# A change to a kernel

A Trainium2 kernel in raw Bass. Each change is traced through the code before it is run; then its result is given, and at the end why.

## The inputs

From the reference program:

~~~python
D_MODEL = 1024
BATCH = 1
SEQ = 1024
DEPTH = 1
CHUNK = 64
D_MIX = D_MODEL
D_A = D_MIX // 2
H_A = 4
C_A = D_A // H_A
MIX_BLOCK = 128
D_B = D_MIX - D_A
HEAD_DIM = 64
H_B = D_B // HEAD_DIM
KV_B = 2
GQA = H_B // KV_B
WINDOW = 128
WIN_CHUNKS = WINDOW // CHUNK
N_BUCKETS = 32
MAX_DISTANCE = 128
IN_WIDTH = 2 * D_A + D_B + 2 * KV_B * HEAD_DIM
D_FF = -(-8 * D_MODEL // (3 * 256)) * 256
EPS = 1e-6
NEG = -1e30
kernel_name = "hybrid_sgu_swa_sink_t5_trunk"
_drawn_inputs = setup_inputs
def setup_inputs(seed: int = 0) -> dict:
    key = jax.random.key(seed)
    ks = jax.random.split(key, 18)
    f32 = jnp.float32
    nrm = lambda k, shape, s: jax.random.normal(k, shape, f32) * s
    return {
        "x": nrm(ks[0], (BATCH, SEQ, D_MODEL), 1.0),
        "mix_norm_g": 1.0 + nrm(ks[1], (DEPTH, D_MODEL), 0.05),
        "w_in": nrm(ks[2], (DEPTH, D_MODEL, IN_WIDTH), D_MODEL ** -0.5),
        "sgu_ln_g": 1.0 + nrm(ks[3], (DEPTH, D_A), 0.05),
        "sgu_ln_b": nrm(ks[4], (DEPTH, D_A), 0.02),
        "sgu_w": nrm(ks[5], (DEPTH, H_A, MIX_BLOCK, MIX_BLOCK), MIX_BLOCK ** -0.5),
        "sgu_b": 1.0 + nrm(ks[6], (DEPTH, H_A, MIX_BLOCK), 0.1),
        "sinks": nrm(ks[7], (DEPTH, H_B), 0.5),
        "rel_bias": nrm(ks[8], (N_BUCKETS, H_B), 0.5),
        "group_norm_g": 1.0 + nrm(ks[9], (DEPTH, D_MIX), 0.05),
        "w_out": nrm(ks[10], (DEPTH, D_MIX, D_MODEL), D_MIX ** -0.5),
        "ffn_norm_g": 1.0 + nrm(ks[11], (DEPTH, D_MODEL), 0.05),
        "w_gate": nrm(ks[12], (DEPTH, D_MODEL, D_FF), D_MODEL ** -0.5),
        "w_up": nrm(ks[13], (DEPTH, D_MODEL, D_FF), D_MODEL ** -0.5),
        "w_down": nrm(ks[14], (DEPTH, D_FF, D_MODEL), D_FF ** -0.5),
        "final_norm_g": 1.0 + nrm(ks[15], (D_MODEL,), 0.05),
    }
def setup_inputs(seed=0):
    import zlib
    import numpy as np
    out = dict(_drawn_inputs(seed))
    spreads = {}
    factors = {'sgu_ln_g': 11.454, 'sgu_ln_b': 27.865, 'sinks': 46.696, 'sgu_b': 3.105}
    for name, (base, spread) in spreads.items():
        noise = np.random.default_rng([zlib.crc32(name.encode()), seed]).standard_normal(out[name].shape)
        drawn = base * np.exp(spread * noise) if base else spread * noise
        out[name] = __import__('jax').numpy.asarray(drawn.astype(out[name].dtype))
    for name, factor in factors.items():
        out[name] = (out[name] * factor).astype(out[name].dtype)
    return out
~~~

## The kernel

This version passes the check below. Parts that the changes do not touch are left out, as marked.

~~~python
import concourse.bass as bass
from concourse import mybir
from contextlib import ExitStack
def bucket_runs(chunk, window, n_buckets, max_distance):
    nb = n_buckets // 2
    exact = nb // 2
    assert max_distance == exact * 2 ** ((nb - exact) // 2)
    def bucket(rel):
        n = abs(rel)
        far = n if n < exact else min(exact + (n * n // (exact * exact)).bit_length() - 1, nb - 1)
        return (nb if rel > 0 else 0) + far
    runs = []
    for at, rel in enumerate(range(1 - window, chunk)):
        if runs and runs[-1][0] == bucket(rel):
            runs[-1][2] = at + 1
        else:
            runs.append([bucket(rel), at, at + 1])
    return runs
def hybrid_trunk_layer(nc, x, xT, mix_gT, w_in, sgu_ln_g, sgu_ln_b, sgu_w, sgu_b, sinks, rel_bias,
                       group_norm_g, w_out, ffn_norm_g, w_gate, w_up, w_down, final_norm_g, out):
    F32, F32R = mybir.dt.float32, mybir.dt.float32r
    ALU, ACT, AX = mybir.AluOpType, mybir.ActivationFunctionType, mybir.AxisListType
    P = 128
    ROWS, D = x.shape
    T = ROWS // P
    K = D // P
    DA = sgu_ln_g.shape[0]
    HA = sgu_w.shape[0]
    NBUCK, HB = rel_bias.shape
    DH = (D - DA) // HB
    KV = 2
    G = HB // KV
    CH = 64
    NCH = ROWS // CH
    WIN = 2 * CH
    KW = CH + P
    FT = w_gate.shape[1] // P
    IT = FT // 2
    HALF = ROWS // 2
    EPS, NEG = 1e-6, -1e30
    SCALE = DH ** -0.5
    C = 512
    HT = T // 2
    assert T == 8 and K == 8 and HA == 4 and G == 4 and D == 2 * C and DA == C
    BASE = -(-(nc.sbuf_usable_end - nc.sbuf_bytes_remaining) // 64) * 64
    def at(name, kb, shape, dtype=F32):
        n = 4
        for s in shape[1:]:
            n *= s
        offset = BASE + int(kb * 1024)
        assert offset + n <= nc.sbuf_usable_end, name
        return nc.alloc_sbuf_tensor_at(name, shape, dtype, offset=offset)
# ... lines 53 to 73 left out
    NV = K + 2 * HA
# ... lines 75 to 78 left out
    S = at("S", 8, [P, KV, 2, 2, WIN])
# ... lines 80 to 91 left out
    QT = HT
# ... lines 93 to 97 left out
    COMBO_RAW = {"T1": T14_raw[:, :, 0], "T4": T14_raw[:, :, 1], "T2": T23_raw[:, :, 0], "T3": T23_raw[:, :, 1], "B22": B22_raw[:]}
    COMBO_LO = {"T1": T14_lo[:, :, 0], "T4": T14_lo[:, :, 1], "T2": T23_lo[:, :, 0], "T3": T23_lo[:, :, 1], "B22": B22_lo[:]}
    COMBO_HI = {n: at(n + "_hi", a, [P, QT, 4, P], F32R)[:] for n, a in (("T2", 8), ("T1", 16), ("T3", 32), ("T4", 40), ("B22", 48))}
    COMBO_HI.update(B11=B11[:, :, 0], B21=B21[:, :, 0])
    COMBO_LO.update(B11=B11[:, :, 1], B21=B21[:, :, 1])
    LO_AT = {"P1": (168, 172), "P2": (176, 180), "P3": (184, 186), "P4": (88, 92), "P5": (72, 76), "P6": (64, 68), "P7": (80, 84)}
    HI_AT = {"P1": (170, 174), "P2": (178, 182), "P3": (202, 204), "P4": (90, 94), "P5": (74, 78), "P6": (66, 70), "P7": (82, 86)}
# ... lines 105 to 114 left out
    WQ = C // 2
    wd = at("wd", 162, [P, 4, WQ])
    SLOTS_AT = (128, 136, 144, 152, 64, 72, 80, 112, 120, 88, 96, 104)
    NSLOT = len(SLOTS_AT)
# ... lines 119 to 124 left out
    Y = at("Y", 32, [P, T, D])
# ... lines 126 to 128 left out
    def cols(n):
        c0[0] += n
        assert c0[0] <= 256
        return small[:, c0[0] - n:c0[0]]
# ... lines 133 to 137 left out
    ssqB, msB, rB = cols(T), cols(T), cols(T)
# ... lines 139 to 145 left out
    bias_dram = nc.dram_tensor("bias_by_offset", [CH, HB, KW], F32, kind="Internal")
    x2_dram = nc.dram_tensor("x2_rows", [T, P, D], F32, kind="Internal")
    a_dram = {n: nc.dram_tensor(f"act_{n}", [IT, P, C], F32, kind="Internal") for n in ("A11", "A12", "A22", "S1", "S2", "S3", "S4")}
    wT_dram = nc.dram_tensor("w_down_T", [IT, 4, P, C], F32, kind="Internal")
# ... lines 150 to 157 left out
    COL = {"k": 2 * DA + HB * DH, "v": 2 * DA + HB * DH + KV * DH}
    ITEMS = ["k", "v", "u0", "u1", "u2", "u3", "A0", "A1", "A2", "q0", "A3", "q1", "q2", "q3"]
    SLOT = {"k": 0, "v": 1, "u0": 2, "u1": 3, "u2": 0, "u3": 1, "q0": 2, "q1": 3, "q2": 0, "q3": 1}
    UNITS = [(c, h) for c in ("k", "v", "u0", "u1", "u2", "u3") for h in range(2)]
    UNITS += [(f"q{t}", h) for h in range(2) for t in range(G)]
    FREE = {"u2": 2, "u3": 4, "q0": 6, "q1": 8, "q2": 10, "q3": 12}
    NI, NU0, NQ0, NQ1 = len(ITEMS), 4, 12, 16
    NU = len(UNITS)
    PR = ("P1", "P2", "P6", "P5", "P7", "P3", "P4")
    OPENS = ("P1", "P2", "P5")
    ROWS_OF = {"P1": "B11", "P2": "B21", "P3": "B22", "P4": "T4", "P5": "T1", "P6": "T2", "P7": "T3"}
    IDX = {(p, m): 2 * n + m for n, p in enumerate(PR) for m in range(2)}
    NP = 2 * len(PR)
    PREP = [[("P1", 0), ("P1", 1), ("P2", 0), ("P6", 0), ("P2", 1), ("P6", 1)] + [(p, m) for p in ("P5", "P4", "P7", "P3") for m in range(2)]]
    PREP += [[(p, m) for p in ("P1", "P2", "P6", "P4", "P5", "P7", "P3") for m in range(2)]] * (IT - 1)
    SUMS = [[(n, m) for n in order for m in range(2)] for order in [("S1", "S2", "S4", "S3")] + [("S1", "S2", "S3", "S4")] * (IT - 1)]
    WD_AT = [[0]] + [[2 * i - 1, 2 * i] for i in range(1, IT - 1)] + [[2 * IT - 3, 2 * IT - 2, 2 * IT - 1]]
    OUT = [(0, 0), (0, 1)] + [u for r in range(T - 1) for u in ((r + 1, 0), (r + 1, 1), (r, 2), (r, 3))] + [(T - 1, 2), (T - 1, 3)]
    def out_at(r, n):
        return OUT.index((r, n)) + 1
    H2_BANK = {(r, kh): 7 for r in range(T) for kh in range(2)}
    H2_BANK.update({(T - 2, 1): 2, (T - 1, 0): 0, (T - 1, 1): 1})
    COMBOS = ("T1", "T3", "B22", "T4")
    BANK_A = ((3, 4), (2, 7))
    BANK_B, BANK_C = (5, 6), (0, 1)
    DOWN_BANK = {"P1": (2, 7, 5, 6), "P2": (3, 4, 0, 1)}
    DOWN_BANK.update(P6=DOWN_BANK["P1"], P7=DOWN_BANK["P1"], P4=DOWN_BANK["P1"], P5=DOWN_BANK["P2"], P3=DOWN_BANK["P2"])
    DOWN_A = {"P1": "A11", "P2": "A12", "P3": "S4", "P4": "A22", "P5": "S1", "P6": "S2", "P7": "S3"}
    DOWN_T = {"P5": 1, "P6": 3, "P7": 0, "P4": 2}
    DOWN_W = {"P1": (0, 0), "P2": (1, 0), "P3": (1, 1)}
    DOWN_Y = {"P1": (0, 0), "P2": (0, 0), "P6": (0, 1), "P5": (HT, 1), "P7": (HT, 1), "P3": (0, 1), "P4": (HT, 0)}
    STEPS = [(p, j) for p in PR for j in range(IT)]
    NSTEP = len(STEPS)
    AHEAD = 5
    def bank(i, p, m):
        return BANK_A[i % 2][m] if p in ("P1", "P6", "P7", "P4") else BANK_B[m] if p == "P2" else BANK_C[m]
    def summed_at(i, n, m):
        return 8 * i + SUMS[i].index((n, m)) + 1
    def split_at(i, p, m):
        return NP * i + PREP[i].index((p, m)) + 1
    def done_at(i, p, m):
        return NP * i + IDX[p, m] + 1
    WARM = 15
    ROOT_BANK, MIX_BANK = (2, 7), (3, 6)
    STORES = [[slice(0, D)]] * (T - 1) + [[slice(0, C), slice(C, D)]]
    with ExitStack() as ctx:
        ps = ctx.enter_context(nc.psum_tensor("ps", [P, 8, C], F32))
        def sem(name):
            return ctx.enter_context(nc.semaphore(name))
# ... lines 207 to 216 left out
        LOADED = [16 if k == 0 else 32 for k in range(K)]
# ... lines 218 to 229 left out
        p_T, pT_ready, pv_done, ybraw_ready, yb_hi_ready, yb_ready, yb_squared, yb_summed, yb_halved, yb_T, yb_totalled, msB_ready, rB_ready = (
            sem(n) for n in ("p_T", "pT_ready", "pv_done", "ybraw_ready", "yb_hi_ready", "yb_ready", "yb_squared", "yb_summed", "yb_halved", "yb_T", "yb_totalled",
                             "msB_ready", "rB_ready"))
# ... lines 233 to 253 left out
        def _(sp):
            def x_load(r):
                if r >= 4:
                    sp.wait_ge(x_sq, r - 3)
                sp.dma_start(xs[r % 4][:], xt[r]).then_inc(x_in[r % 4], 16)
            def xT_load(h, k):
                if h:
                    sp.wait_ge(hT_hi_ready, k + 1)
                sp.dma_start(hT_raw[h][:, k, :], xT[h, k]).then_inc(block_in[k], 16)
# ... lines 263 to 278 left out
            for k in range(K):
                sp.dma_start(wv_raw[k // 2][:, k % 2, :], w_in_k[:, k, DA:2 * DA]).then_inc(block_in[k] if k else wv0_in, 16)
                xT_load(0, k)
            sp.dma_start(rel_rep[:].rearrange("p b h -> p (b h)"),
                         rel_bias.rearrange("b h -> (b h)").partition_broadcast(CH)).then_inc(rel_in, 16)
            sp.dma_start(vecs[0:HA, :], group_norm_g[0:DA].rearrange("(k p) -> k p", p=P)).then_inc(setup_in, 16)
            sp.dma_start(vecs[HA:K, :].rearrange("t (g d) -> t g d", g=KV),
                         group_norm_g[DA:D].rearrange("(g t d) -> t g d", g=KV, t=G)).then_inc(setup_in, 16)
            sp.dma_start(vecs[K:K + HA, :], sgu_ln_g.rearrange("(k p) -> k p", p=P)).then_inc(setup_in, 16)
            sp.dma_start(vecs[K + HA:NV, :], sgu_ln_b.rearrange("(k p) -> k p", p=P)).then_inc(setup_in, 16)
# ... lines 289 to 388 left out
            def wd_load(n):
                i, q = n // 2, n % 2
                if n:
                    sp.wait_ge(wd_out, 16 * n)
                for f in range(2):
                    src = w_down_f[2 * i + f].rearrange("p (h n) -> p h n", h=2)[:, :, q * WQ:(q + 1) * WQ]
                    sp.dma_start(wd[:, 2 * f:2 * f + 2, :], src).then_inc(wd_in, 16)
            def wd_store(n):
                i, q = n // 2, n % 2
                sp.wait_ge(wd_summed, 4 * n + 4)
                dst = wT_dram.ap()[i].rearrange("t p n -> p t n")[:, :, q * WQ:(q + 1) * WQ]
                sp.dma_start(dst, wd[:]).then_inc(wd_out, 16)
            def step_load(s):
                p, j = STEPS[s]
                n = s % NSLOT
                if s >= NSLOT:
                    sp.wait_ge(step_done, s - NSLOT + 1)
                sp.dma_start(ra[n][:], a_dram[DOWN_A[p]].ap()[j]).then_inc(step_in[n], 16)
                if p in DOWN_W:
                    f, h = DOWN_W[p]
                    src = w_down_f[2 * j + f][:, h * C:(h + 1) * C]
                else:
                    src = wT_dram.ap()[j, DOWN_T[p]]
                sp.dma_start(rb[n][:], src).then_inc(step_in[n], 16)
# ... lines 413 to 481 left out
        def _(pool):
# ... lines 483 to 485 left out
            nc.gpsimd.affine_select(out=ident[:], in_=ident[:], compare_op=ALU.not_equal, fill=1.0, base=0,
                                    pattern=[[-1, P]], channel_multiplier=1).then_inc(ident_ready, 1)
            def root(src, ms, dst, n, mse, done, value):
                nc.gpsimd.tensor_scalar(ms, src, 1.0 / n, EPS, ALU.mult, ALU.add).then_inc(mse, 1)
                pool.wait_ge(mse, value)
                nc.gpsimd.tensor_tensor(dst, ms, minus_half[:, 0:dst.shape[1]], ALU.pow).then_inc(done, 1)
            def x_roots(h):
                cs = slice(HT * h, HT * h + HT)
                pool.wait_ge(x_sq, HT * h + HT)
                root(ssq_x[:, cs], ms_x[:, cs], rstd_x[:, cs], D, x_mse, x_rstd, h + 1)
            def v_root(r):
                pool.wait_ge(v_stats, r + 1)
                nc.gpsimd.tensor_scalar(ms_v[:, r:r + 1], mv_v[:, 2 * r + 1:2 * r + 2], EPS, None, ALU.add).then_inc(v_mse, 1)
                pool.wait_ge(v_mse, r + 1)
                nc.gpsimd.tensor_tensor(rstd_v[:, r:r + 1], ms_v[:, r:r + 1], minus_half[:, 0:1], ALU.pow).then_inc(v_rstd, 1)
# ... lines 501 to 519 left out
            def w_sum(i, n, m):
                sub = nc.gpsimd.tensor_tensor
                if n == "S1":
                    pool.wait_ge(A2_in[m], 32 * (i + 1))
                    if i:
                        pool.wait_ge(prod_done, done_at(i - 1, "P5", m))
                    sub(w_r["P5", m][:], A21s[m][:], A22s[m][:], ALU.add).then_inc(w_summed, 1)
                elif n == "S2":
                    if i:
# ... lines 529 to 538 left out
                else:
                    pool.wait_ge(A12_in[m], 16 * (i + 2))
                    if i:
                        pool.wait_ge(prod_done, done_at(i - 1, "P3", m))
                    pool.wait_ge(w_summed, summed_at(i, "S2", m))
                    sub(w_r["P3", m][:], w_r["P2", m][:], w_r["P6", m][:], ALU.subtract).then_inc(w_summed, 1)
            def yb_sums(r):
                pool.wait_ge(yb_squared, r + 1)
                nc.gpsimd.tensor_tensor(yb_sq[:, 0:2], yb_sq[:, 0:2], yb_sq[:, 2:4], ALU.add).then_inc(yb_halved, 1)
                pool.wait_ge(yb_halved, r + 1)
                if r:
                    pool.wait_ge(yb_T, r)
                nc.gpsimd.tensor_tensor(yb_sum4[:], yb_sq[:, 0], yb_sq[:, 1], ALU.add).then_inc(yb_summed, 1)
            yb_sums(0)
            for r in range(T):
                pool.wait_ge(yb_totalled, r + 1)
                root(ssqB[:, r:r + 1], msB[:, r:r + 1], rB[:, r:r + 1], DA, msB_ready, rB_ready, r + 1)
                if r == T - 1:
                    pool.wait_ge(out_done, out_at(T - 1, 1))
                    for n, m in SUMS[0][:2]:
                        w_sum(0, n, m)
                if r >= 1:
                    pool.wait_ge(x2_sq, r)
                    root(ssq2[:, r - 1:r], ms2[:, r - 1:r], rstd2[:, r - 1:r], D, ms2_ready, rstd2_ready, r)
                if r + 1 < T:
                    yb_sums(r + 1)
            for n, m in SUMS[0][2:5]:
                w_sum(0, n, m)
            def wd_sums(q):
                n = 4 * q
                pool.wait_ge(wd_in, 32 * (q + 1))
                for d, x, y in ((1, 1, 0), (3, 3, 1), (2, 2, 3), (0, 3, 0)):
                    nc.gpsimd.tensor_tensor(wd[:, d, :], wd[:, x, :], wd[:, y, :], ALU.subtract).then_inc(wd_summed, 1)
                    n += 1
                    pool.wait_ge(wd_summed, n)
            def a_sums(i):
                pool.wait_ge(a_ready, 4 * i + 3)
                if i:
                    pool.wait_ge(A12_S_out, 80 * i)
                nc.gpsimd.tensor_tensor(Q1[:], U2[:], U5[:], ALU.add).then_inc(a_summed, 1)
                if i:
                    pool.wait_ge(A12_S_out, 80 * i)
# ... lines 581 to 588 left out
            pool.wait_ge(x2_sq, T)
            root(ssq2[:, T - 1:T], ms2[:, T - 1:T], rstd2[:, T - 1:T], D, ms2_ready, rstd2_ready, T)
            w_sum(0, *SUMS[0][5])
            pool.wait_ge(x2n_ready, T)
# ... lines 593 to 609 left out
            pool.wait_ge(half_sq, HT)
            nc.gpsimd.tensor_scalar(ms_h, ssq_h, 1.0 / D, EPS, ALU.mult, ALU.add).then_inc(half_mse, 1)
            pool.wait_ge(half_mse, 1)
            for r in range(HT, T):
                pool.wait_ge(ssq_ready, r + 1)
                nc.gpsimd.tensor_scalar(ms_f[:, r:r + 1], ssq_f[:, r:r + 1], 1.0 / D, ms_h[:, r - HT:r - HT + 1], ALU.mult, ALU.add).then_inc(fin_mse, 1)
                pool.wait_ge(fin_mse, r + 1)
                nc.gpsimd.tensor_tensor(rstd_f[:, r:r + 1], ms_f[:, r:r + 1], minus_half[:, 0:1], ALU.pow).then_inc(fin_rstd, 1)
        @block.tensor
        def _(pe):
            mm = nc.tensor.matmul
            def split_mm(dst, lhs, rhs, start, stop, onto=False):
                mm(dst, lhs[0], rhs[0], start=start, stop=False, skip_group_check=onto)
                mm(dst, lhs[0], rhs[1], start=False, stop=False, skip_group_check=onto)
                return mm(dst, lhs[1], rhs[0], start=False, stop=stop, skip_group_check=onto)
            def gate_block(h, k):
                pe.wait_ge(hT_ready, K * h + k + 1)
                if h == 0:
                    pe.wait_ge(wv_split, k + 1)
                for t in range(HT):
                    rows = slice(t * P, (t + 1) * P)
                    last = split_mm(ps[:, HT * h + t, :], (hT_hi[h][:, k, rows], hT_lo[h][:, k, rows]), (wv_hi[:, k], wv_lo[:, k]), k == 0, k == K - 1)
                    if k == K - 1:
                        last.then_inc(va_done, 1)
            def roots_T(h):
                pe.wait_ge(x_rstd, h + 1)
                pe.wait_ge(v_ready, HT * h + 3 + h)
                for t in range(HT):
                    r = HT * h + t
                    last = nc.tensor.transpose(ps[:, ROOT_BANK[h], t * P:(t + 1) * P], rstd_x[:, r:r + 1].to_broadcast([P, P]), ident[:])
                last.then_inc(rstd_T, 1)
# ... lines 641 to 671 left out
            def unit(j):
                c, half = UNITS[j]
                pe.wait_ge(item_split, ITEMS.index(c) + 1)
                if NU0 + 2 <= j < NQ0 + 2:
                    pe.wait_ge(ya_mul, j - 1 - NU0)
                elif j >= 2:
                    pe.wait_ge(unit_out, j - 1)
                s = SLOT[c]
                for k in range(K):
                    last = split_mm(ps[:, j % 2, :], (w_hi[s][:, k], w_lo[s][:, k]), (hT_hi[half][:, k], hT_lo[half][:, k]), k == 0, k == K - 1)
                last.then_inc(unit_done, 1)
            def spatial(m):
                h, half = m // 2, m % 2
                pe.wait_ge(vn_ready, T)
                if m >= 2:
                    pe.wait_ge(ya_mixed, m - 1)
                else:
                    pe.wait_ge(Bc_ready, 1)
                for t in range(HT):
                    last = mm(ps[:, MIX_BANK[m % 2], t * P:(t + 1) * P], vn[:, HT * half + t, h * P:(h + 1) * P], sgu_wT[:, h, :], start=True, stop=True)
                last.then_inc(mix_done, 1)
            def ya_totals():
                pe.wait_ge(ya_summed, 2 * HA - 2)
                for half in range(2):
                    for t in range(HT):
                        last = nc.tensor.transpose(ps[:, ROOT_BANK[half], t * P:(t + 1) * P], ya_raw[half][:, t * P:(t + 1) * P], ident[:])
                last.then_inc(ya_total, 1)
            def value_windows(w):
                if w in (0, 3):
                    pe.wait_ge(ya_mixed, 2 * HA)
                else:
                    pe.wait_ge(ya_summed, 2 * HA - 2)
                for c in range(4):
                    a = (4 * w + c) * CH
                    last = nc.tensor.transpose(ps[:, 3 + w, c * P:(c + 1) * P], vT[:, a:a + WIN], ident[:])
                last.then_inc(vwin_T, 1)
# ... lines 708 to 740 left out
            def probs_T(r, ci):
                pe.wait_ge(pn_ready, r + 1)
                if ci == 1:
                    pe.wait_ge(pT_ready, 2 * r + 1)
                for g in range(KV):
                    for tp in range(2):
                        last = nc.tensor.transpose(ps[:, 5, (2 * g + tp) * P:(2 * g + tp + 1) * P], S[:, g, ci, tp, :], ident[:])
                last.then_inc(p_T, 1)
            def values(r):
                pe.wait_ge(pT_ready, 2 * r + 2)
                if r:
                    pe.wait_ge(yb_totalled, r)
                for ci in range(2):
                    for g in range(KV):
                        last = mm(ps[g * DH:(g + 1) * DH, 6, ci * G * CH:(ci + 1) * G * CH], V2[:, 2 * r + ci, g, :], pT[:, ci, g * G * CH:(g + 1) * G * CH],
                                  start=True, stop=True)
                last.then_inc(pv_done, 1)
            def yb_rows(r):
                pe.wait_ge(yb_summed, r + 1)
                nc.tensor.transpose(ps[:, 6, 0:P], yb_sum4[:], ident[:]).then_inc(yb_T, 1)
            unit(NQ1)
            logits(0)
# ... lines 763 to 834 left out
            def product(i, p, m):
# ... lines 836 to 850 left out
                elif p == "P2":
# ... lines 852 to 855 left out
                    else:
                        pe.wait_ge(yb_totalled, T)
                elif p == "P6":
                    pe.wait_ge(copied, 6 * i + 1 + m)
# ... lines 860 to 883 left out
            def down_tile(s, n, start, stop):
                p, j = STEPS[s]
                rows = slice(n * P, (n + 1) * P)
                slot = s % NSLOT
                return split_mm(ps[:, DOWN_BANK[p][n], :], (ra_hi[slot][:, rows], ra_lo[slot][:, rows]), (rb_hi[slot][:], rb_lo[slot][:]), start, stop, p not in OPENS)
# ... lines 889 to 912 left out
        def _(act_e):
            actv = nc.scalar.activation
            def square(r):
                act_e.wait_ge(x_in[r % 4], 16 * (r // 4 + 1))
                actv(xs[r % 4][:], xs[r % 4][:], ACT.Square, accum_out=ssq_x[:, r:r + 1]).then_inc(x_sq, 1)
            def xT_block(h, k):
                act_e.wait_ge(block_in[k], LOADED[k] + 16 * h)
                actv(hT_hi[h][:, k, :], hT_raw[h][:, k, :], ACT.Copy).then_inc(hT_hi_ready, 1)
            def wv_block(k):
                if k == 0:
                    act_e.wait_ge(wv0_in, 32)
                else:
                    act_e.wait_ge(block_in[k], LOADED[k])
                actv(wv_hi[:, k, :], wv_raw[k // 2][:, k % 2, :], ACT.Copy, scale=mix_g[:, k:k + 1]).then_inc(wv_hi_ready, 1)
            def gated_rows(r):
                act_e.wait_ge(va_done, r + 1)
                act_e.wait_ge(x_rstd, r // HT + 1)
                if r >= 4:
                    act_e.wait_ge(vn_ready, r - 3)
                actv(v_sb[r % 4][:], ps[:, r, :], ACT.Gelu_apprx_tanh, scale=rstd_x[:, r:r + 1]).then_inc(v_ready, 1)
            ARRIVED = [0, 0]
            def item(c):
# ... lines 935 to 937 left out
                if c[0] == "A":
                    m = int(c[1])
                    if m == 0:
                        act_e.wait_ge(va_done, T)
                        act_e.wait_ge(gains_ready, 1)
                    actv(woA_hi[:, m, :], raw[n % 2][:], ACT.Copy, scale=grp_g[:, m:m + 1]).then_inc(item_hi, 1)
                else:
                    if c in FREE:
# ... lines 946 to 971 left out
            def roots_copy(h):
                act_e.wait_ge(rstd_T, h + 1)
                if h:
                    act_e.wait_ge(setup_T, 1)
                actv(roots[h][:], ps[:, ROOT_BANK[h], :], ACT.Copy).then_inc(roots_ready, 1)
            roots_copy(0)
            for r in range(HT, T):
                gated_rows(r)
            roots_copy(1)
            def u_gelu(m):
                act_e.wait_ge(unit_out, NU0 + m + 1)
                u = ps[:, (NU0 + m) % 2, :]
                actv(u, u, ACT.Gelu_apprx_tanh).then_inc(u_ready, 1)
            def ya_hi_rows(m):
                h, half = m // 2, m % 2
                act_e.wait_ge(ya_mul, m + 1)
                if m == 0:
                    act_e.wait_ge(bias_out, 16)
                actv(ya[:, HT * half:HT * half + HT, 0, h, :], ya_raw[m % 2][:].rearrange("p (t n) -> p t n", n=P), ACT.Copy).then_inc(ya_hi_ready, 1)
            def ya_square(m):
                h, half = m // 2, m % 2
                act_e.wait_ge(ya_ready, m + 1)
                dst = ps[:, 4 + half, :] if h == 0 else ya_raw[half][:]
                actv(dst, ya_raw[half][:], ACT.Square).then_inc(ya_squared, 1)
            item("u2")
            item("u3")
            NEXT = {0: ["A0"], 1: ["A1"], 2: ["A2"], 3: ["q0"], 4: ["A3"], 5: ["q1"], 7: ["q2"]}
# ... lines 999 to 1007 left out
            def probabilities(r):
                act_e.wait_ge(negm_ready, r + 1)
                for g in range(KV):
                    for ci in range(2):
                        for tp in range(2):
                            n = 4 * g + 2 * ci + tp
                            last = actv(S[:, g, ci, tp, :], S[:, g, ci, tp, :], ACT.Exp, bias=neg_m[:, n:n + 1], accum_out=den[:, n:n + 1])
                    if g == 0:
                        yield
                last.then_inc(p_ready, 1)
                act_e.wait_ge(sinkd_ready, r + 1)
                actv(sink_e, sink_d, ACT.Exp).then_inc(sinke_ready, 1)
                yield
            def probs_to_sbuf(r, ci):
                act_e.wait_ge(p_T, 2 * r + ci + 1)
                if r:
                    act_e.wait_ge(pv_done, r)
                actv(pT[:, ci, :], ps[:, 5, :], ACT.Copy).then_inc(pT_ready, 1)
            def yb_to_sbuf(r):
                act_e.wait_ge(pv_done, r + 1)
                if r:
                    act_e.wait_ge(yb_ready, r)
                actv(yb_raw[:].rearrange("p t (c q) -> p t c q", c=2), ps[:, 6, :].rearrange("p (c t q) -> p t c q", c=2, t=G),
                     ACT.Copy).then_inc(ybraw_ready, 1)
                act_e.wait_ge(ybraw_ready, r + 1)
                if r >= 2:
                    act_e.wait_ge(out_done, out_at(r - 2, 3))
                actv(yb[r % 2][:, 0], yb_raw[:], ACT.Copy).then_inc(yb_hi_ready, 1)
            def yb_square(r):
                act_e.wait_ge(ybraw_ready, r + 1)
                if r:
                    act_e.wait_ge(yb_summed, r)
                else:
                    act_e.wait_ge(unit_out, NQ1)
                actv(yb_sq[:], yb_raw[:], ACT.Square).then_inc(yb_squared, 1)
            def yb_totals(r):
                act_e.wait_ge(yb_T, r + 1)
                actv(ps[:, 6, 0:P], ps[:, 6, 0:P], ACT.Copy, accum_out=ssqB[:, r:r + 1]).then_inc(yb_totalled, 1)
            def woB_piece(t):
                act_e.wait_ge(block_in[t], LOADED[t] + 48)
                if t == 0:
                    act_e.wait_ge(unit_done, NU)
                actv(woB_hi[:, t, :], woB_raw[t][:], ACT.Copy, scale=grp_g[:, HA + t:HA + t + 1]).then_inc(woB_hi_ready, 1)
            def x2_square(r):
                act_e.wait_ge(out_added, out_at(r, 3))
                if r and r < T - 1:
                    act_e.wait_ge(h2_T, 2 * r)
                actv((x2n if r < T - 1 else x2_sq_last)[:], xr[r % 3][:], ACT.Square, accum_out=ssq2[:, r:r + 1]).then_inc(x2_sq, 1)
            def h2_split(r, kh):
                flat = "p k n -> p (k n)"
                act_e.wait_ge(h2_T, 2 * r + kh + 1)
                src = ps[:, H2_BANK[r, kh], :]
                if r < HT:
                    actv((B11, B21)[kh][:, r, 0].rearrange(flat), src, ACT.Copy)
                    actv(T14_raw[:, r, kh].rearrange(flat), src, ACT.Copy).then_inc(combo_raw, 1)
                else:
                    dst = B22_raw[:, r - HT] if kh else T23_raw[:, r - HT, 1]
                    actv(dst.rearrange(flat), src, ACT.Copy).then_inc(combo_raw, 1)
            def T2_hi(t):
                act_e.wait_ge(T2_raw, t + 1)
                if t == 0:
                    act_e.wait_ge(pv_done, T)
                    act_e.wait_ge(p_T, 2 * T)
                actv(COMBO_HI["T2"][:, t].rearrange("p k n -> p (k n)"), T23_raw[:, t, 0].rearrange("p k n -> p (k n)"), ACT.Copy).then_inc(combo_hi, 1)
            def combo_to_hi(n):
                act_e.wait_ge(out_done, 4 * T)
                act_e.wait_ge(h2_ready, 2 * T - 2 if n == "T1" else 2 * T)
                actv(COMBO_HI[n].rearrange("p t k n -> p t (k n)"), COMBO_RAW[n].rearrange("p t k n -> p t (k n)"), ACT.Copy).then_inc(combo_hi, 1)
            def weight_hi(i, p, m):
                if p == "P1":
                    act_e.wait_ge(A11_in[m], 16 * (i + 1))
                elif p == "P2":
                    act_e.wait_ge(A12_in[m], 16 * (i + 2))
                elif p == "P4":
                    act_e.wait_ge(A2_in[m], 32 * (i + 1))
                    if i:
                        act_e.wait_ge(prod_done, done_at(i - 1, "P4", m))
                    else:
                        act_e.wait_ge(out_done, out_at(T - 1, 1))
                else:
                    act_e.wait_ge(w_summed, summed_at(i, {"P5": "S1", "P6": "S2", "P7": "S3", "P3": "S4"}[p], m))
                    if i == 0 and p == "P3":
                        act_e.wait_ge(x2n_ready, T)
                src = A22s[m] if p == "P4" else w_r[p, m]
                actv(w_h[p, m][:], src[:], ACT.Copy).then_inc(w_hi_ready, 1)
            for _half in probabilities(0):
                pass
            probs_to_sbuf(0, 0)
            probs_to_sbuf(0, 1)
            yb_to_sbuf(0)
            yb_square(0)
            for _half in probabilities(1):
                pass
            woB_piece(0)
            woB_piece(1)
            woB_piece(2)
            yb_totals(0)
            for r in range(T):
                if r + 1 < T:
                    probs_to_sbuf(r + 1, 0)
                if r == 0:
                    woB_piece(3)
                if r:
                    x2_square(r - 1)
                if r + 1 < T:
                    probs_to_sbuf(r + 1, 1)
                    if r:
                        yb_totals(r)
                    if r:
                        h2_split(r - 1, 0)
                exps = probabilities(r + 2) if r + 2 < T else None
                if exps:
                    next(exps)
                if r + 1 < T:
                    yb_to_sbuf(r + 1)
                if r + 1 < T:
                    yb_square(r + 1)
                if exps:
                    next(exps)
                if r and r + 1 < T:
                    h2_split(r - 1, 1)
                if r == T - 2:
                    yb_totals(r + 1)
                if r == T - 3:
                    weight_hi(0, "P1", 0)
                    weight_hi(0, "P1", 1)
                if r == T - 2:
                    T2_hi(0)
                    T2_hi(1)
            weight_hi(0, "P2", 0)
            weight_hi(0, "P6", 0)
            weight_hi(0, "P2", 1)
            x2_square(T - 1)
            weight_hi(0, "P6", 1)
            def copy_product(i, n):
                p, m = (("P1", 0), ("P1", 1), ("P6", 0), ("P6", 1), ("P5", 0), ("P5", 1))[n]
                act_e.wait_ge(prod_done, done_at(i, p, m))
                if i == 0 and n == 0:
# ... lines 1146 to 1169 left out
                else:
# ... lines 1171 to 1174 left out
                    else:
                        act_e.wait_ge(w_summed, summed_at(0, "S3", 0))
                actv(dst[:], ps[:, bank(i, p, m), :], ACT.Copy).then_inc(copied, 1)
            def gate_silu(i, n):
                if n < 3:
                    g = (G1, G5, G2)[n]
                    act_e.wait_ge(c_summed, 6 * i + 2 * n + 1)
                    actv(g[:], g[:], ACT.Silu).then_inc(silu_done, 1)
                else:
                    act_e.wait_ge(prod_done, done_at(i, "P4", 0))
                    act_e.wait_ge(a_ready, 4 * i + 2)
                    actv(G5[:], ps[:, bank(i, "P4", 0), :], ACT.Silu).then_inc(silu_done, 1)
            def step_to_hi(s):
                n = s % NSLOT
                act_e.wait_ge(step_in[n], 32 * (s // NSLOT + 1))
                actv(ra_hi[n][:], ra[n][:], ACT.Copy).then_inc(step_hi, 1)
                actv(rb_hi[n][:], rb[n][:], ACT.Copy).then_inc(step_hi, 1)
            for i in range(IT):
                nxt = i + 1 if i + 1 < IT else None
# ... lines 1194 to 1249 left out
            def row_square(r):
                if r < HT:
                    act_e.wait_ge(y_added, HT * (len(PR) - 2) + r + 1)
                    act_e.wait_ge(half_sq, HT)
                    if r:
                        act_e.wait_ge(ssq_ready, r)
                    actv(junk[:], Y[:, r, :], ACT.Square, accum_out=ssq_f[:, r:r + 1]).then_inc(ssq_ready, 1)
                else:
                    act_e.wait_ge(y_added, HT * (len(PR) - 1) + r - HT + 1)
                    act_e.wait_ge(ssq_ready, r)
                    actv(junk[:, 0:C], Y[:, r, 0:C], ACT.Square, accum_out=ssq_f[:, r:r + 1]).then_inc(ssq_ready, 1)
            for s in range(4, NSTEP):
                step_to_hi(s)
            for r in range(HT, T):
# ... lines 1264 to 1267 left out
                else:
                    act_e.wait_ge(half_sq, r - HT)
                actv(junk[:, C:D], Y[:, r, C:D], ACT.Square, accum_out=ssq_h[:, r - HT:r - HT + 1]).then_inc(half_sq, 1)
            for r in range(T):
                row_square(r)
        @block.vector
        def _(dve):
            tt, ts, stt = nc.vector.tensor_tensor, nc.vector.tensor_scalar, nc.vector.scalar_tensor_tensor
            copy = nc.vector.tensor_copy
            def xT_lo(h, k):
                dve.wait_ge(hT_hi_ready, K * h + k + 1)
                tt(hT_lo[h][:, k, :], hT_raw[h][:, k, :], hT_hi[h][:, k, :].bitcast(F32), ALU.subtract).then_inc(hT_ready, 1)
            def wv_block(k):
                dve.wait_ge(wv_hi_ready, k + 1)
                stt(wv_lo[:, k, :], wv_raw[k // 2][:, k % 2, :], mix_g[:, k:k + 1], wv_hi[:, k, :].bitcast(F32), ALU.mult, ALU.subtract).then_inc(wv_split, 1)
            def v_normal(r):
                dve.wait_ge(v_ready, r + 1)
                if r:
                    dve.wait_ge(v_stats, r)
                nc.vector.bn_stats(st_v, v_sb[r % 4][:]).then_inc(v_bn, 1)
                dve.wait_ge(v_bn, r + 1)
                nc.vector.bn_aggr(mv_v[:, 2 * r:2 * r + 2], st_v).then_inc(v_stats, 1)
            def v_centre(r):
                dve.wait_ge(v_rstd, r + 1)
                ts(vn[:, r, :], v_sb[r % 4][:], mv_v[:, 2 * r:2 * r + 1], rstd_v[:, r:r + 1], ALU.subtract, ALU.mult).then_inc(vn_ready, 1)
            def item(c):
                n = ITEMS.index(c)
                dve.wait_ge(item_hi, n + 1)
                if c[0] == "A":
                    m = int(c[1])
                    stt(woA_lo[:, m, :], raw[n % 2][:], grp_g[:, m:m + 1], woA_hi[:, m, :].bitcast(F32), ALU.mult, ALU.subtract).then_inc(item_split, 1)
                else:
                    s = SLOT[c]
                    for k in range(K):
                        last = stt(w_lo[s][:, k, :], raw[n % 2][:, k * P:(k + 1) * P], mix_g[:, k:k + 1], w_hi[s][:, k, :].bitcast(F32), ALU.mult, ALU.subtract)
                    last.then_inc(item_split, 1)
            def setup_copies():
                dve.wait_ge(setup_T, 2)
                copy(gains, ps[:, 4, 0:NV]).then_inc(gains_ready, 1)
                copy(sgu_wT[:].rearrange("p h n -> p (h n)"), ps[:, 5, :]).then_inc(wT_copied, 1)
                dve.wait_ge(wT_copied, 1)
                nc.vector.memset(sgu_wT[CH:P, :, 0:CH], 0.0).then_inc(wT_ready, 1)
            def offsets():
                dve.wait_ge(rowsum_done, 1)
# ... lines 1312 to 1362 left out
            def ya_mix(m):
# ... lines 1364 to 1373 left out
                stt(ya_raw[m % 2][:].rearrange("p (t n) -> p t n", n=P), ps[:, MIX_BANK[m % 2], :].rearrange("p (t n) -> p t n", n=P), ln_g[:, h:h + 1],
                    Bc[:, h, :].unsqueeze(1).to_broadcast([P, HT, P]), ALU.mult, ALU.add).then_inc(ya_mixed, 1)
            def ya_gate(m):
                dve.wait_ge(ya_mixed, m + 1)
                dve.wait_ge(u_ready, m + 1)
                tt(ya_raw[m % 2][:], ya_raw[m % 2][:], ps[:, (NU0 + m) % 2, :], ALU.mult).then_inc(ya_mul, 1)
            def ya_lo_rows(m):
                h, half = m // 2, m % 2
                rows = slice(HT * half, HT * half + HT)
                dve.wait_ge(ya_hi_ready, m + 1)
                tt(ya[:, rows, 1, h, :], ya_raw[m % 2][:].rearrange("p (t n) -> p t n", n=P), ya[:, rows, 0, h, :].bitcast(F32), ALU.subtract).then_inc(ya_ready, 1)
            def ya_sum(m):
                h, half = m // 2, m % 2
                dve.wait_ge(ya_squared, m + 1)
                total = ps[:, 4 + half, :]
                tt(ya_raw[half][:] if h == HA - 1 else total, total, ya_raw[half][:], ALU.add).then_inc(ya_summed, 1)
            def value_copy(w):
                dve.wait_ge(vwin_T, w + 1)
                copy(V2[:, 4 * w:4 * w + 4].rearrange("p c a d -> p (c a d)"), ps[:, 3 + w, :]).then_inc(vwin_ready, 1)
            NEXT = {0: ["A0"], 1: ["A1"], 2: ["A2"], 3: ["q0"], 4: ["A3"], 5: ["q1"], 7: ["q2"]}
# ... lines 1394 to 1423 left out
            def add_bias(r):
# ... lines 1425 to 1430 left out
                for g in range(KV):
                    last = tt(S[:, g].rearrange("p c a j -> p c (a j)"), ps[:, 3 + g, :].rearrange("p (c n) -> p c n", c=2),
                              bias[:, g].rearrange("p a j -> p (a j)").unsqueeze(1).to_broadcast([P, 2, 2 * WIN]), ALU.add)
                    last.then_inc(s_added, 1)
                dve.wait_ge(s_added, 2 * r + 3 if r else 2)
                if r == 0:
                    for g in range(KV):
                        last = nc.vector.memset(S[:, g, 0, :, 0:CH], NEG)
                    last.then_inc(s_added, 1)
                    dve.wait_ge(s_added, 3)
            def maxima(r):
                nc.vector.tensor_reduce(smax, S[:].rearrange("p g c a j -> p (g c a) j"), AX.X, ALU.max).then_inc(s_max, 1)
                dve.wait_ge(s_max, r + 1)
                stt(neg_m, smax, -1.0, neg_sink, ALU.mult, ALU.min).then_inc(negm_ready, 1)
                dve.wait_ge(negm_ready, r + 1)
                tt(sink_d, neg_m, neg_sink, ALU.subtract).then_inc(sinkd_ready, 1)
            def normal_probs(r):
                dve.wait_ge(p_ready, r + 1)
                dve.wait_ge(sinke_ready, r + 1)
                tt(den_all, den, sink_e, ALU.add).then_inc(den_ready, 1)
                dve.wait_ge(den_ready, r + 1)
                nc.vector.reciprocal(rden, den_all).then_inc(rden_ready, 1)
                dve.wait_ge(rden_ready, r + 1)
                flat = S[:].rearrange("p g c a j -> p (g c a) j")
                tt(flat, flat, rden.unsqueeze(2).to_broadcast([P, HB, WIN]), ALU.mult).then_inc(pn_ready, 1)
            def yb_lo(r):
                dve.wait_ge(yb_hi_ready, r + 1)
                tt(yb[r % 2][:, 1], yb_raw[:], yb[r % 2][:, 0].bitcast(F32), ALU.subtract).then_inc(yb_ready, 1)
            def woB_piece(t):
                dve.wait_ge(woB_hi_ready, t + 1)
                stt(woB_lo[:, t, :], woB_raw[t][:], grp_g[:, HA + t:HA + t + 1], woB_hi[:, t, :].bitcast(F32), ALU.mult, ALU.subtract).then_inc(woB_split, 1)
            def add_out(r, n):
                u, h = out_at(r, n) - 1, n % 2
                cs = slice(h * C, (h + 1) * C)
                dve.wait_ge(out_done, u + 1)
                if n == 0:
                    dve.wait_ge(x_in[r % 3], 32 + 16 * (r // 3 + 1))
                    if r == 0:
                        dve.wait_ge(rA_ready, 1)
                if n == 2:
                    dve.wait_ge(rB_ready, r + 1)
                    dve.wait_ge(out_added, out_at(r, 1))
                scale = (rA if n < 2 else rB)[:, r:r + 1]
                stt(xr[r % 3][:, cs], ps[:, u % 3, :], scale, xr[r % 3][:, cs], ALU.mult, ALU.add).then_inc(out_added, 1)
            def norm_x2(r):
                if r == 0:
                    dve.wait_ge(ffng_in, 16)
                else:
                    dve.wait_ge(h2_T, 2 * r)
                dve.wait_ge(rstd2_ready, r + 1)
                if r == T - 1:
                    stt(x2n[:, 0:C], xr[r % 3][:, 0:C], rstd2[:, r:r + 1], ffn_gB[:, 0:C], ALU.mult, ALU.mult).then_inc(x2n_half, 1)
                    stt(x2n[:, C:D], xr[r % 3][:, C:D], rstd2[:, r:r + 1], ffn_gB[:, C:D], ALU.mult, ALU.mult).then_inc(x2n_ready, 1)
                    return
                stt(x2n[:], xr[r % 3][:], rstd2[:, r:r + 1], ffn_gB[:], ALU.mult, ALU.mult).then_inc(x2n_ready, 1)
            def h2_lo(r, kh):
                flat = "p k n -> p (k n)"
                if r < HT:
                    dve.wait_ge(combo_raw, 2 * r + kh + 1)
                    hi, lo = ((B11, B21)[kh][:, r, hl].rearrange(flat) for hl in range(2))
                    tt(lo, ps[:, 7, :], hi.bitcast(F32), ALU.subtract).then_inc(h2_ready, 1)
                    return
                t = r - HT
                T1, T4, T2 = (x.rearrange(flat) for x in (T14_raw[:, t, 0], T14_raw[:, t, 1], T23_raw[:, t, 0]))
                dve.wait_ge(combo_raw, 2 * r + kh + 1)
                if kh == 0:
                    tt(T1, ps[:, H2_BANK[r, kh], :], T1, ALU.subtract).then_inc(h2_ready, 1)
                else:
                    dve.wait_ge(h2_ready, 2 * r + (r < T - 1))
                    tt(T2, ps[:, H2_BANK[r, kh], :], T1, ALU.subtract).then_inc(T2_raw, 1)
                    if r < T - 2:
                        h2_T3(r)
                    dve.wait_ge(T2_raw, t + 1)
                    tt(T4, T4, T2, ALU.subtract).then_inc(T4_raw, 1)
            def h2_T3(r):
                T3 = T23_raw[:, r - HT, 1].rearrange("p k n -> p (k n)")
                dve.wait_ge(combo_raw, 2 * r + 2)
                tt(T3, ps[:, H2_BANK[r, 1], :], T3, ALU.subtract).then_inc(h2_ready, 1)
            def T2_to_lo(t):
                flat = "p k n -> p (k n)"
                dve.wait_ge(combo_hi, t + 1)
                dve.wait_ge(T4_raw, t + 1)
                tt(T23_lo[:, t, 0].rearrange(flat), T23_raw[:, t, 0].rearrange(flat), COMBO_HI["T2"][:, t].rearrange(flat).bitcast(F32),
                   ALU.subtract).then_inc(combo_ready, 1)
            def combo_to_lo(n):
                c = "p t k n -> p t (k n)"
                dve.wait_ge(combo_hi, HT + COMBOS.index(n) + 1)
                tt(COMBO_LO[n].rearrange(c), COMBO_RAW[n].rearrange(c), COMBO_HI[n].rearrange(c).bitcast(F32), ALU.subtract).then_inc(combo_ready, 1)
            def weight_lo(i, p, m):
                dve.wait_ge(w_hi_ready, split_at(i, p, m))
                if p == "P1" and i:
                    dve.wait_ge(w_summed, summed_at(i, "S3", m))
                elif p == "P2":
                    dve.wait_ge(w_summed, summed_at(i, "S4", m))
                elif p == "P5":
                    dve.wait_ge(w_summed, summed_at(i, "S2", m))
                elif p == "P6":
                    dve.wait_ge(w_summed, summed_at(i, "S4", m))
                src = A22s[m] if p == "P4" else w_r[p, m]
                tt(w_l[p, m][:], src[:], w_h[p, m][:].bitcast(F32), ALU.subtract).then_inc(w_split, 1)
# ... lines 1531 to 1544 left out
            woB_piece(1)
            for r in range(T):
                if r:
                    norm_x2(r - 1)
                if r and r + 1 < T:
                    add_out(r + 1, 0)
                if r + 2 < T:
                    add_bias(r + 2)
                    maxima(r + 2)
                if r == 0:
                    woB_piece(2)
                    woB_piece(3)
                if r + 1 < T:
                    if r:
                        h2_lo(r - 1, 0)
                    add_out(r + 1, 1)
                    yb_lo(r + 1)
                add_out(r, 2)
                if r + 2 < T:
                    normal_probs(r + 2)
                if r and r + 1 < T:
                    h2_lo(r - 1, 1)
                add_out(r, 3)
                if r == T - 2:
                    T2_to_lo(0)
                    T2_to_lo(1)
                if r == T - 3:
                    weight_lo(0, "P1", 0)
                    weight_lo(0, "P1", 1)
            weight_lo(0, "P2", 0)
            weight_lo(0, "P6", 0)
            norm_x2(T - 1)
            h2_lo(T - 2, 0)
            h2_lo(T - 2, 1)
            weight_lo(0, "P2", 1)
            def sum_product(i, n):
                g, m = n // 2, n % 2
                dst = ((G1, U1[i % 2]), (G5, U5), (G2, U2))[g][m]
                p = ("P2", "P7", "P3")[g]
                dve.wait_ge(prod_done, done_at(i, p, m))
                dve.wait_ge(copied, 6 * i + (1, 5, 3)[g] + m)
                tt(dst[:], ps[:, bank(i, p, m), :], dst[:], ALU.add).then_inc(c_summed, 1)
            def gate(i, n):
                dve.wait_ge(silu_done, 4 * i + n + 1)
# ... lines 1589 to 1600 left out
            def step_to_lo(s):
                n = s % NSLOT
                dve.wait_ge(step_hi, 2 * s + 1)
                tt(ra_lo[n][:], ra[n][:], ra_hi[n][:].bitcast(F32), ALU.subtract)
                dve.wait_ge(step_hi, 2 * s + 2)
                tt(rb_lo[n][:], rb[n][:], rb_hi[n][:].bitcast(F32), ALU.subtract).then_inc(step_split, 1)
# ... lines 1607 to 1667 left out
            def add_product(q, n):
# ... lines 1669 to 1679 left out
                if q:
                    dve.wait_ge(y_added, HT * q)
                tt(Y[:, r0 + n, cs], ps[:, DOWN_BANK[p][n], :], Y[:, r0 + n, cs], ALU.add).then_inc(y_added, 1)
            def final(r):
                dve.wait_ge(fin_rstd, r + 1)
                for cs in STORES[r]:
                    stt(Y[:, r, cs], Y[:, r, cs], rstd_f[:, r:r + 1], fin_g[:, cs], ALU.mult, ALU.mult).then_inc(fin_ready, 1)
# ... lines 1687 to 1701 left out
_INS = ["x", "xT", "mix_gT", "w_in", "sgu_ln_g", "sgu_ln_b", "sgu_w", "sgu_b", "sinks", "rel_bias",
        "group_norm_g", "w_out", "ffn_norm_g", "w_gate", "w_up", "w_down", "final_norm_g"]
def kernel(**inputs):
# ... lines 1705 to 1712 left out
    for name in _INS:
# ... lines 1714 to 1717 left out
        args.append(nc.dram_tensor(f"in_{name}", a.shape, _mybir.dt.from_np(a.dtype), kind="ExternalInput").ap())
    shape = arrays["in_x"].shape
    out = nc.dram_tensor("out_0", shape, _mybir.dt.float32, kind="ExternalOutput").ap()
# ... lines 1721 to 1724 left out
~~~

## The check

Each version is built for the chip and then run in the instruction-level simulator with its race detector on. The run must end, and the outputs must be finite and agree with the reference within bounds. A version can fail by a data race, a semaphore race, a deadlock, NaN or inf, wrong values, a read of memory that it has not written, or a refusal by the build. The simulator fills memory that was never written with NaN and refuses most reads of bytes that still belong to an earlier tile.

## Change 1, to the kernel above

~~~diff
--- before.py
+++ after.py
@@ -551,8 +551,6 @@
                 nc.gpsimd.tensor_tensor(yb_sum4[:], yb_sq[:, 0], yb_sq[:, 1], ALU.add).then_inc(yb_summed, 1)
             yb_sums(0)
             for r in range(T):
-                pool.wait_ge(yb_totalled, r + 1)
-                root(ssqB[:, r:r + 1], msB[:, r:r + 1], rB[:, r:r + 1], DA, msB_ready, rB_ready, r + 1)
                 if r == T - 1:
                     pool.wait_ge(out_done, out_at(T - 1, 1))
                     for n, m in SUMS[0][:2]:
@@ -560,6 +558,8 @@
                 if r >= 1:
                     pool.wait_ge(x2_sq, r)
                     root(ssq2[:, r - 1:r], ms2[:, r - 1:r], rstd2[:, r - 1:r], D, ms2_ready, rstd2_ready, r)
+                pool.wait_ge(yb_totalled, r + 1)
+                root(ssqB[:, r:r + 1], msB[:, r:r + 1], rB[:, r:r + 1], DA, msB_ready, rB_ready, r + 1)
                 if r + 1 < T:
                     yb_sums(r + 1)
             for n, m in SUMS[0][2:5]:
@@ -1040,9 +1040,6 @@
                 else:
                     act_e.wait_ge(unit_out, NQ1)
                 actv(yb_sq[:], yb_raw[:], ACT.Square).then_inc(yb_squared, 1)
-            def yb_totals(r):
-                act_e.wait_ge(yb_T, r + 1)
-                actv(ps[:, 6, 0:P], ps[:, 6, 0:P], ACT.Copy, accum_out=ssqB[:, r:r + 1]).then_inc(yb_totalled, 1)
             def woB_piece(t):
                 act_e.wait_ge(block_in[t], LOADED[t] + 48)
                 if t == 0:
@@ -1101,7 +1098,6 @@
             woB_piece(0)
             woB_piece(1)
             woB_piece(2)
-            yb_totals(0)
             for r in range(T):
                 if r + 1 < T:
                     probs_to_sbuf(r + 1, 0)
@@ -1112,22 +1108,18 @@
                 if r + 1 < T:
                     probs_to_sbuf(r + 1, 1)
                     if r:
-                        yb_totals(r)
-                    if r:
                         h2_split(r - 1, 0)
                 exps = probabilities(r + 2) if r + 2 < T else None
                 if exps:
                     next(exps)
                 if r + 1 < T:
                     yb_to_sbuf(r + 1)
-                if r + 1 < T:
-                    yb_square(r + 1)
                 if exps:
                     next(exps)
                 if r and r + 1 < T:
                     h2_split(r - 1, 1)
-                if r == T - 2:
-                    yb_totals(r + 1)
+                if r + 1 < T:
+                    yb_square(r + 1)
                 if r == T - 3:
                     weight_hi(0, "P1", 0)
                     weight_hi(0, "P1", 1)
@@ -1456,6 +1448,9 @@
             def yb_lo(r):
                 dve.wait_ge(yb_hi_ready, r + 1)
                 tt(yb[r % 2][:, 1], yb_raw[:], yb[r % 2][:, 0].bitcast(F32), ALU.subtract).then_inc(yb_ready, 1)
+            def yb_totals(r):
+                dve.wait_ge(yb_T, r + 1)
+                nc.vector.tensor_reduce(ssqB[:, r:r + 1], ps[:, 6, 0:P], AX.X, ALU.add).then_inc(yb_totalled, 1)
             def woB_piece(t):
                 dve.wait_ge(woB_hi_ready, t + 1)
                 stt(woB_lo[:, t, :], woB_raw[t][:], grp_g[:, HA + t:HA + t + 1], woB_hi[:, t, :].bitcast(F32), ALU.mult, ALU.subtract).then_inc(woB_split, 1)
@@ -1557,8 +1552,11 @@
                 if r + 1 < T:
                     if r:
                         h2_lo(r - 1, 0)
+                    yb_totals(r)
                     add_out(r + 1, 1)
                     yb_lo(r + 1)
+                else:
+                    yb_totals(r)
                 add_out(r, 2)
                 if r + 2 < T:
                     normal_probs(r + 2)
~~~

### Trace

1. Hunks in order.
   - Pool loop: the `ssqB` root (`yb_totalled`, `msB_ready`, `rB_ready`) moves below the `ssq2` root, and at r=7 also below the `out_done` wait and two `w_sum` calls.
   - ScalarE: the definition of `yb_totals` and its three calls go (bank 6, `ssqB`, `yb_T`, `yb_totalled`).
   - ScalarE: `yb_square(r + 1)` moves behind the second `next(exps)` and `h2_split(r - 1, 1)`.
   - VectorE: a new `yb_totals` uses `tensor_reduce` over `ps[:, 6, 0:P]`. It is called after `h2_lo(r - 1, 0)` for r=0..6 and before `add_out(7, 2)` for r=7.

2. Is the new operand legal? The input is fp32 in PSUM, one tensor, reduced along the free dimension by `AX.X`. The output is a `[P,1]` fp32 column in SBUF. The Trainium skill's PSUM page lets VectorE read PSUM. The old Copy with `accum_out` summed the same 128 numbers into the same column, so only rounding order can differ. The old in-place rewrite of bank 6 has no printed reader. Legal, same value.

3. Does every row still get one total? The calls give r=0..6 in the `if r + 1 < T` arm and r=7 in the `else`, which is eight increments in order from one engine. The Pool waits 1..8 match them, and `values(r)` waits for r. No wait can be met by a different increment.

4. Can bank 6 collide now that VectorE reads it? For row 1, `yb_rows(1)` fires `yb_T` to 2, and `dve.wait_ge(yb_T, 2)` precedes the read. The next bank 6 writer is `values(2)`, behind `pe.wait_ge(yb_totalled, 2)`. ScalarE's `yb_to_sbuf(2)` reads bank 6 only after `pv_done` reaches 3, hence after that. In the other direction, `yb_rows(1)` needs `yb_summed` 2, from `yb_squared` 2, from a square that waits `ybraw_ready` 2, so ScalarE's read of bank 6 has completed. After row 7, the P2 product has `pe.wait_ge(yb_totalled, T)` in its printed branch. Ordered on all three engines.

5. Does the later `yb_square` expose `yb_raw` or `yb_sq`? The overwrite of `yb_raw` by `yb_to_sbuf(2)` waits `pv_done` 3; `values(2)` waited `yb_totalled` 2, which follows `yb_T` 2, `yb_summed` 2 and `yb_squared` 2. So square 1 has finished, and `yb_ready` 2 covers `yb_lo(1)`. The square's own output waits `yb_summed`, so Pool has finished with `yb_sq`. Pool writes `yb_sum4` only after `yb_T` r. Closed by those waits.

6. Did another ScalarE access depend on the lost `yb_T` wait? At r=6, `T2_hi(0)` writes from 8 KiB for 8 KiB. It carries its own `pv_done` 8 and `p_T` 16, which cover `S` (8 to 12 KiB) and reads of `pT`. `x2_square(7)` waits `out_added` for (7,3), which follows `rB_ready` 8. `weight_hi(0, "P2", 0)` no longer follows `yb_T` 8; whether its bytes touch `yb_sq` or `yb_sum4` depends on omitted allocations, and is not guessed.

7. Can the Pool order make a cycle? At r=3 Pool waits `x2_sq` 3, from `x2_square(2)` at the start of ScalarE trip 3, needing `out_added` for (2,3) from VectorE trip 2 and `h2_T` 4. None of these needs `rB` of row 3. At r=7 the `out_done` wait is for (7,1), which uses no `rB`. `norm_x2(6)` already needed the root behind those `w_sum` calls before `add_out(7, 2)` could run, so `rB_ready` 8 arriving afterwards adds no loop through VectorE.

8. Can VectorE and ScalarE block each other? Trip 0: `maxima(2)`, `woB_piece(3)`, then total 0; ScalarE reaches `woB_piece(3)` after `probs_to_sbuf(1, 0)`, which needs `pv_done` 1 and `p_T` 3, neither dependent on total 0. Trip 3: `h2_lo(2, 0)` needs `combo_raw` 5 from `h2_split(2, 0)`, placed before `yb_to_sbuf(4)`; total 3 then frees `values(4)`, and `yb_lo(4)` comes after it. Trip 6: total 6 precedes `T2_to_lo(0)`, so `values(7)` can feed `T2_hi(0)`. Square 7 ends ScalarE trip 6 ahead of `T2_hi(0)`, and total 7 is in VectorE trip 7. These queues advance.

9. What about TensorE? Total r now sits behind `add_bias(r + 2)` and `h2_lo(r - 1, 0)`, among others; `values(r + 1)` ahead of `logits(r + 2)` or of the first transposes of row r-1 would make a cycle. Likewise `yb_rows(r)` ahead of row r-2's second transposes would block, since square r follows `h2_split(r - 2, 1)`. The issue order is in omitted lines, so this stays open.

10. Weighing: the riskiest new access is VectorE's read of bank 6, closed by `dve.wait_ge(yb_T, r + 1)` before it and `pe.wait_ge(yb_totalled, r)` after it. Printed lines show no race, count mismatch or cycle. The remaining risks are a deadlock through the unseen TensorE order, then an unseen overlap of weight buffers. The forecast is a pass.

Verdict before the run: it passes the check (chance of passing: 77 in 100).

### Result

The version passed the check.

## Why change 1 passed

A near version deadlocked:

~~~text
DeadlockException: Deadlock detected!
simulate(): machine quiescent with 53 timeline(s) still parked — deadlock:
  core 0 I-1207: parked on SemWait { wait: SyncWait { sync_type: semaphore, id: 187, ant_name: Some("yb_totalled"), wait_mode: sem_ge_imm, wait_value: Some(2), wait_reg: None }, receive_overhead_ns: 35 }
  core 0 I-2966: parked on SemWait { wait: SyncWait { sync_type: semaphore, id: 200, ant_name: Some("x2n_ready"), wait_mode: sem_ge_imm, wait_value: Some(1), wait_reg: None }, receive_overhead_ns: 29 }
[cut]
~~~

From that version to this one:

~~~diff
--- before.py
+++ after.py
@@ -552,6 +552,4 @@
             yb_sums(0)
             for r in range(T):
-                pool.wait_ge(yb_totalled, r + 1)
-                root(ssqB[:, r:r + 1], msB[:, r:r + 1], rB[:, r:r + 1], DA, msB_ready, rB_ready, r + 1)
                 if r == T - 1:
                     pool.wait_ge(out_done, out_at(T - 1, 1))
@@ -561,4 +559,6 @@
                     pool.wait_ge(x2_sq, r)
                     root(ssq2[:, r - 1:r], ms2[:, r - 1:r], rstd2[:, r - 1:r], D, ms2_ready, rstd2_ready, r)
+                pool.wait_ge(yb_totalled, r + 1)
+                root(ssqB[:, r:r + 1], msB[:, r:r + 1], rB[:, r:r + 1], DA, msB_ready, rB_ready, r + 1)
                 if r + 1 < T:
                     yb_sums(r + 1)
~~~

The riskiest place is Pool's order in trip r. VectorE now makes total r, and in that trip it first runs `norm_x2(r - 1)`, which holds `dve.wait_ge(rstd2_ready, r + 1)` with its own argument, so `rstd2_ready` must reach r. The passing order runs the `ssq2` root first, then `pool.wait_ge(yb_totalled, r + 1)`. At r=1, `x2_sq` 1 gives `rstd2_ready` 1, `norm_x2(0)` runs, `h2_lo(0, 0)` follows, then total 1 raises `yb_totalled` to 2.

The near version had the two Pool blocks the other way round. Pool waits for `yb_totalled` 2, VectorE for `rstd2_ready` 1 before it can give that total, and only Pool's later root supplies `rstd2_ready`. The message fits: I-1207 is parked on `yb_totalled` 2 (likely Pool) and I-2966 on `x2n_ready` 1, which `norm_x2(0)` would raise (likely TensorE). The VectorE wait is not in the printed part. The rule comes from the code: each queue meets its waits in order.

Before the change the same Pool order was safe, because `yb_totals` sat on ScalarE, where trip 1 reached it without any wait on `rstd2_ready`.

On a chip. No chip run of this version is shown, and a pass in the simulator leaves that open.

The trace in hindsight. The forecast was right. Step 7 decided it only in part: it cleared the `x2_sq` wait of `rB`, but never named that total r waits behind `norm_x2(r - 1)` for Pool's `ssq2` root, the cycle the move prevents. Step 8 also left that Pool link out. Step 6 is false in "`T2_hi(0)` writes from 8 KiB for 8 KiB": it writes one t, 4*128*4 bytes = 2 KiB; the whole buffer is 8 KiB. Step 1 is false in "after `h2_lo(r - 1, 0)` for r=0..6": that call runs only for r=1..6. Step 9 rested on the omitted TensorE order and step 6 partly on omitted allocations; the run settles the deadlock doubt, and reported no race over those buffers.

To carry over. When a reduction moves to another engine's queue, list the waits ahead of it there and check that an engine consuming its result supplies those of them that are its own to supply before it waits for that result.
